# A change to a kernel

A Trainium2 kernel in Tile. Each change is traced through the code before it is run; then its result is given, and at the end why.

## The inputs

From the reference program:

~~~python
D_MODEL = 1024
BATCH = 1
SEQ = 1024
DEPTH = 2
GRID_W = 64
CTX_LEN = 256
MIX_WIDTH = D_MODEL
F_GROUPS = 4
F_CH = MIX_WIDTH // 2 // F_GROUPS
F_WIDTH = F_GROUPS * F_CH
H_DIFF = 4
DH = MIX_WIDTH // 2 // H_DIFF // 2
DV = 2 * DH
QK_WIDTH = H_DIFF * 2 * DH
ATT_WIDTH = H_DIFF * DV
F0 = 0
Q0 = F0 + F_WIDTH
K0 = Q0 + QK_WIDTH
V0 = K0 + QK_WIDTH
G0 = V0 + ATT_WIDTH
EVEN_IN = G0 + MIX_WIDTH
CONV_WIDTH = MIX_WIDTH
CONV_K = 3
ODD_IN = 4 * CONV_WIDTH
N_EVEN = (DEPTH + 1) // 2
N_ODD = DEPTH // 2
ROPE_BASE = 10000.0
Q_BLOCK = 128
EPS = 1e-6
ATTN_SCALE = DH ** -0.5
kernel_name = "hybrid_fourier_diffattn_shortconv_dit"
_drawn_inputs = setup_inputs
def setup_inputs(seed: int = 0) -> dict:
    key = jax.random.key(seed)
    ks = jax.random.split(key, 20)
    f32 = jnp.float32
    D = D_MODEL
    nrm = lambda k, shape, s: (jax.random.normal(k, shape, f32) * s)
    return {
        "x": nrm(ks[0], (BATCH, SEQ, D), 1.0),
        "c": nrm(ks[1], (BATCH, D), 1.0),
        "ctx": nrm(ks[2], (BATCH, CTX_LEN, D), 1.0),
        "c_ctx": nrm(ks[3], (D,), 1.0),
        "norm_g": 1.0 + nrm(ks[4], (DEPTH, D), 0.02),
        "ada_w": nrm(ks[5], (DEPTH, D, 3 * D), D ** -0.5),
        "ada_b": nrm(ks[6], (DEPTH, 3 * D), 0.01),
        "even_w_in": nrm(ks[7], (N_EVEN, D, EVEN_IN), D ** -0.5),
        "even_q_norm": 1.0 + nrm(ks[8], (N_EVEN, DH), 0.02),
        "even_k_norm": 1.0 + nrm(ks[9], (N_EVEN, DH), 0.02),
        "even_lambda_q1": nrm(ks[10], (N_EVEN, DH), 0.1),
        "even_lambda_k1": nrm(ks[11], (N_EVEN, DH), 0.1),
        "even_lambda_q2": nrm(ks[12], (N_EVEN, DH), 0.1),
        "even_lambda_k2": nrm(ks[13], (N_EVEN, DH), 0.1),
        "even_subln": 1.0 + nrm(ks[14], (N_EVEN, DV), 0.02),
        "even_w_out": nrm(ks[15], (N_EVEN, MIX_WIDTH, D), MIX_WIDTH ** -0.5),
        "odd_w_in": nrm(ks[16], (N_ODD, D, ODD_IN), D ** -0.5),
        "odd_conv_w": nrm(ks[17], (N_ODD, CONV_K, CONV_WIDTH), CONV_K ** -0.5),
        "odd_w_out": nrm(ks[18], (N_ODD, CONV_WIDTH, D), CONV_WIDTH ** -0.5),
    }
def setup_inputs(seed=0):
    import zlib
    import numpy as np
    out = dict(_drawn_inputs(seed))
    spreads = {}
    factors = {'even_q_norm': 8.0,
     'even_k_norm': 8.0,
     'even_lambda_q1': 8.0,
     'even_lambda_q2': 3.592,
     'even_subln': 7.583}
    for name, (base, spread) in spreads.items():
        noise = np.random.default_rng([zlib.crc32(name.encode()), seed]).standard_normal(out[name].shape)
        drawn = base * np.exp(spread * noise) if base else spread * noise
        out[name] = __import__('jax').numpy.asarray(drawn.astype(out[name].dtype))
    for name, factor in factors.items():
        out[name] = (out[name] * factor).astype(out[name].dtype)
    return out
~~~

## The kernel

This version passes the check below. Parts that the changes do not touch are left out, as marked.

~~~python
from contextlib import ExitStack
import numpy as np
import concourse.bass as bass
import concourse.tile as tile
from concourse import mybir
F32 = mybir.dt.float32
F32R = mybir.dt.float32r
AF = mybir.ActivationFunctionType
ALU = mybir.AluOpType
AX = mybir.AxisListType
PSUM = bass.MemoryType.PSUM
ENG = mybir.EngineType
MANUAL = {ENG.PE, ENG.DVE, ENG.Activation, ENG.Pool}
P = 128
D = 1024
DV = 128
T = 1024
TC = 256
KT = 8
NTC = TC // P
NK = NTC + T // P
NKEY = NK * P
NH = 4
EPS = 1e-6
LAM0 = 0.2
NB = 512
POOLK = 256
S_C, S_G, S_B, S_CW, S_SUB, S_QG, S_KG, S_L = 0, 16, 32, 80, 104, 105, 169, 233
S_N = 489
def block_kernel(tc, A):
# ... lines 31 to 33 left out
    def opn(name, side="left", space=None):
        kw = dict(name=name, bufs=1, side=side, reuse_waits="tile")
        if space is not None:
            kw["space"] = space
        cm = tc.tile_pool(**kw)
        pools[name] = (cm, cm.__enter__())
        return pools[name][1]
    def cls(*names):
        for n in names:
            pools.pop(n)[0].__exit__(None, None, None)
# ... lines 44 to 51 left out
    small = const.tile([P, S_N], F32, name="small")
    nc.sync.dma_start(out=small, in_=A["small"])
    cst = const.tile([P, 2 + P], F32, name="cst")
    nc.sync.dma_start(out=cst, in_=A["cst"])
    sel, ident = cst[:, 0:2], cst[:, 2:2 + P]
    ones = const.tile([P, P], F32, name="ones")
    nc.vector.memset(ones, 1.0)
    mhalf = const.tile([P, 8], F32, name="mhalf")
    nc.vector.memset(mhalf, -0.5)
    ones_dv = const.tile([P, 1], F32, name="ones_dv")
    nc.vector.memset(ones_dv, 1.0 / P)
    xs = [[None] * KT for _ in range(2)]
    def load_x(half):
        for k in range(KT):
            t = hp.tile([P, NB], F32, name="xt", tag="h", bufs=33)
            nc.sync.dma_start(out=t, in_=A["xT"][k, :, half * NB:(half + 1) * NB])
            xs[half][k] = t
    cs = const.tile([P, KT, 32], F32, name="cs")
    nc.vector.memset(cs, 0.0)
    nc.scalar.activation(
        out=cs[:, :, 0:2], in_=small[:, S_C:S_C + 16].rearrange("p (k r) -> p k r", r=2), func=AF.Silu)
    shiftc = [const.tile([P, KT, 2], F32, name=f"shift{L}") for L in range(2)]
    sc = [const.tile([P, KT, 2], F32, name=f"sc{L}") for L in range(2)]
    gate = [const.tile([P, KT], F32, name=f"gate{L}") for L in range(2)]
    bias1 = const.tile([P, 2, KT], F32, name="bias1")
# ... lines 77 to 79 left out
    def ada_load(L, j):
        ts = []
        for q in range(2):
            t = adap.tile([P, 4, NB], F32, name="ada_raw", bufs=3)
            nc.sync.dma_start(out=t, in_=A["ada"][L, j, q])
            ts.append(t)
        return ts
    def ada_half(ps, ts, kk):
        for i in range(4):
            nc.tensor.matmul(ps[32 * i:32 * i + 32, :], lhsT=cs[:, i + 4 * kk, :], rhs=ts[kk][:, i, :],
                             start=kk == 0, stop=kk == 1)
    def ada_mul(L, j, ts=None):
        ts = ts or ada_load(L, j)
        ps = pst.tile([P, NB], F32, name="ps_ada", tag="t", bufs=2)
        for kk in range(2):
            ada_half(ps, ts, kk)
        return ada_ev(ps)
    def ada_ev(ps):
        ev = post.tile([P, NB], F32, name="ada_ev", tag="o", bufs=3)
        nc.scalar.copy(out=ev, in_=ps)
        return ev
    def ada_col(L, j, ev):
        ps2 = pst.tile([P, 8], F32, name="ps_col", tag="t", bufs=2)
# ... lines 103 to 106 left out
        if j < 4:
# ... lines 108 to 114 left out
            nc.vector.tensor_tensor(
                out=sc[L][:, ks, :], in0=sc[L][:, ks, :],
                in1=small[:, S_G + 8 * L + 2 * j:S_G + 8 * L + 2 * j + 2].unsqueeze(2).broadcast_to([P, 2, 2]),
                op=ALU.mult)
        else:
            ks = slice(4 * (j - 4), 4 * (j - 4) + 4)
            nc.vector.tensor_tensor(
# ... lines 122 to 125 left out
    def wraw():
        if wsrc:
            raw = wp.tile([P, P * KT], F32, name="wraw", bufs=2)
            nc.sync.dma_start(out=raw, in_=wsrc.pop(0))
            wq.append(raw)
    def whalf(raw, w, c, eng):
        nc.scalar.copy(out=w[0][:, c], in_=raw[:, c])
        eng.tensor_tensor(out=w[1][:, c], in0=raw[:, c], in1=f32(w[0][:, c]), op=ALU.subtract)
    def wtiles():
        pool, nhi = wpools[0]
        wpools.append(wpools.pop(0))
        W.append(tuple(pool.tile([P, P * KT], F32R, name=q, bufs=nhi) for q in ("whi", "wlo")))
        return W[-1]
    def wnext(n=1, eng=nc.gpsimd):
        for _ in range(n):
            if not wq:
                return
            whalf(wq.pop(0), wtiles(), slice(0, P * KT), eng)
            wraw()
    def squares_sum(tiles, n, pool):
        a = [pool.tile([P, NB], F32, name="ssq", tag="th", bufs=2) for _ in range(2)]
        def step(k):
            dst = a[k % 2]
            if k < 2:
                nc.scalar.activation(out=dst[:, :n], in_=tiles[k], func=AF.Square)
            else:
                sq = pool.tile([P, NB], F32, name="sq", tag="o", bufs=3)
                nc.scalar.activation(out=sq[:, :n], in_=tiles[k], func=AF.Square)
                nc.vector.tensor_add(out=dst[:, :n], in0=dst[:, :n], in1=sq[:, :n])
            if k == KT - 1:
                nc.vector.tensor_add(out=a[0][:, :n], in0=a[0][:, :n], in1=a[1][:, :n])
        return step, a[0]
    def token_sums(a, n):
        ps = pst.tile([P, 8], F32, name="ps_ss", tag="t", bufs=2)
        for i in range(n // P):
            nc.tensor.matmul(ps[:, i:i + 1], lhsT=a[:, i * P:(i + 1) * P], rhs=ones[:, 0:1], start=True, stop=True)
        return ps
    def rms_diag(ps, n, pool, tag):
        nt = n // P
        rs = const.tile([P, 4], F32, name="rs", bufs=2)
        nc.vector.tensor_scalar(out=rs[:, :nt], in0=ps[:, :nt], scalar1=1.0 / D, scalar2=EPS,
                                op0=ALU.mult, op1=ALU.add)
        nc.gpsimd.tensor_tensor(out=rs[:, :nt], in0=rs[:, :nt], in1=mhalf[:, :nt], op=ALU.pow)
        dg = pool.tile([P, NB], F32, name="dg", tag=tag[0], bufs=tag[1])
        nc.vector.tensor_tensor(out=dg[:, :n].rearrange("p (t q) -> p t q", t=nt),
                                in0=ident.unsqueeze(1).broadcast_to([P, nt, P]),
                                in1=rs[:, :nt].unsqueeze(2).broadcast_to([P, nt, P]), op=ALU.mult)
        return dg
    def rms_rows(dg, n, pool, tag):
        psr = pst.tile([P, NB], F32, name="ps_r", tag="t", bufs=2)
        nc.tensor.matmul(psr[:, :n], lhsT=ones, rhs=dg[:, :n], start=True, stop=True)
        r = pool.tile([P, NB], F32, name="r", tag=tag[0], bufs=tag[1])
        nc.scalar.copy(out=r[:, :n], in_=psr[:, :n])
        return r
    def modulated(xs, n, L, ks, col, pool, tag, bufs, eng):
        hs = []
        for k in ks:
            x = xs[k]
            nc.vector.tensor_scalar(out=x, in0=x, scalar1=sc[L][:, k, col:col + 1],
                                    scalar2=shiftc[L][:, k, col:col + 1], op0=ALU.mult, op1=ALU.add)
            hi = pool.tile([P, n], F32R, name="hhi", tag=tag, bufs=bufs)
            nc.scalar.copy(out=hi, in_=x)
            hs.append((hi, pool.tile([P, n], F32R, name="hlo", tag=tag, bufs=bufs)))
        for k, (hi, lo) in zip(ks, hs):
            eng.tensor_tensor(out=lo, in0=xs[k], in1=f32(hi), op=ALU.subtract)
        return hs
    post = opn("post", "right")
    l2 = const.tile([P, 2], F32, name="l2")
    neglam = const.tile([P, 1], F32, name="neglam")
    g08 = const.tile([P, 1], F32, name="g08")
    def lam():
        lw = post.tile([P, 2, 64], F32, name="lw", tag="sqk", bufs=1)
        l4 = small[:, S_L:S_L + 256].rearrange("p (v d) -> p v d", v=4)
        nc.vector.tensor_mul(out=lw, in0=l4[:, 0:4:2, :], in1=l4[:, 1:4:2, :])
        nc.vector.tensor_reduce(out=l2, in_=lw, op=ALU.add, axis=AX.X)
        nc.scalar.activation(out=l2, in_=l2, func=AF.Exp)
        nc.vector.tensor_sub(out=neglam, in0=l2[:, 1:2], in1=l2[:, 0:1])
        nc.vector.tensor_scalar(out=neglam, in0=neglam, scalar1=-LAM0, scalar2=None, op0=ALU.add)
        nc.vector.tensor_scalar(out=g08, in0=small[:, S_SUB:S_SUB + 1], scalar1=1.0 - LAM0, scalar2=None,
                                op0=ALU.mult)
    gains = post.tile([P, 2, 64], F32, name="gains")
    nc.vector.tensor_scalar(out=gains[:, 0, :], in0=small[:, S_QG:S_QG + 64], scalar1=0.125, scalar2=None,
                            op0=ALU.mult)
    nc.vector.tensor_copy(out=gains[:, 1, :], in_=small[:, S_KG:S_KG + 64])
    kd = tc.dram_tile((2, 2 * NH, P, NK, P), F32, name="kd")
    qd = tc.dram_tile((2 * NH, P, KT, P), F32, name="qd")
    vd = tc.dram_tile((NH, P, NK, P), F32, name="vd")
    def proj_step(ps, tt, c, k):
        if tt < NTC:
            hh, hl = (a[:, tt * P:(tt + 1) * P] for a in HC[k])
        else:
            half, o = divmod(tt - NTC, 4)
            hh, hl = (a[:, o * P:(o + 1) * P] for a in H[half][k])
        whi, wlo = (w[:, (k % 2) * NB:(k % 2 + 1) * NB] for w in W[(0, 4, 8, 20)[c] + k // 2])
        nc.tensor.matmul(ps, lhsT=hh, rhs=whi, start=k == 0, stop=False)
        nc.tensor.matmul(ps, lhsT=hl, rhs=whi, start=False, stop=False)
        nc.tensor.matmul(ps, lhsT=hh, rhs=wlo, start=False, stop=k == KT - 1)
    jobs = []
    def tick():
        if jobs:
            jobs.pop(0)()
    def proj_tok(tt, c, at=()):
        ps = acc.tile([P, NB], F32, name="ps_tok", tag="acc", bufs=6)
        for k in range(KT):
            if k in at:
                tick()
            proj_step(ps, tt, c, k)
        return ps
    def qk_a(ps, w, tt):
        sq = post.tile([P, NB], F32, name="sqk", bufs=1)
        nc.scalar.activation(out=sq, in_=ps, func=AF.Square)
        s8 = post.tile([P, 8], F32, name="s8", bufs=2)
        nc.vector.tensor_reduce(out=s8, in_=sq.rearrange("p (a d) -> p a d", d=64), op=ALU.add, axis=AX.X)
        nc.gpsimd.tensor_scalar(out=s8, in0=s8, scalar1=1.0 / 64, scalar2=EPS, op0=ALU.mult, op1=ALU.add)
        nc.gpsimd.tensor_tensor(out=s8, in0=s8, in1=mhalf, op=ALU.pow)
        kn = post.tile([P, NB], F32, name="kn", bufs=2)
        k3 = kn.rearrange("p (a d) -> p a d", d=64)
        nc.vector.tensor_tensor(out=k3, in0=ps.rearrange("p (a d) -> p a d", d=64),
                                in1=s8.unsqueeze(2).broadcast_to([P, 8, 64]), op=ALU.mult)
        ctx_ = w == 1 and tt < NTC
        if not ctx_:
            t = tt - NTC
            t1, t2 = gt[w]
            o = post.tile([P, NB], F32, name="ko", tag="o", bufs=3)
            o5 = o.rearrange("p (a c s j) -> p a c s j", a=8, c=2, s=2)
            k5 = kn.rearrange("p (a c s j) -> p a c s j", a=8, c=2, s=2)
            g2 = t2[:, t, :].rearrange("p (c s j) -> p c s j", c=2, s=2)
            for s in range(2):
                nc.vector.tensor_tensor(out=o5[:, :, :, s, :], in0=k5[:, :, :, 1 - s, :],
                                        in1=g2[:, :, s, :].unsqueeze(1).broadcast_to([P, 8, 2, 16]), op=ALU.mult)
            nc.vector.tensor_tensor(out=k3, in0=k3, in1=t1[:, t:t + 1, :].broadcast_to([P, 8, 64]), op=ALU.mult)
        ods = []
        for b in range(2):
            od = post.tile([P, 4, 2, 64], F32, name="od", bufs=4)
            kb = k3[:, 4 * b:4 * b + 4, :]
            if ctx_:
                nc.vector.tensor_tensor(out=od[:, :, 0, :], in0=kb, op=ALU.mult,
                                        in1=gains[:, 1:2, :].broadcast_to([P, 4, 64]))
            else:
                ob = o.rearrange("p (a d) -> p a d", d=64)[:, 4 * b:4 * b + 4, :]
                nc.vector.tensor_add(out=od[:, :, 0, :], in0=ob, in1=kb)
            nc.scalar.copy(out=od[:, :, 1, :], in_=od[:, :, 0, :])
            ods.append(od)
        return ods, w, tt
    def qk_b(ods, w, tt):
        for b in range(2):
            jobs.append(lambda b=b: qk_t(ods[b], b, w, tt))
    def qk_t(od, b, w, tt):
        pt = pst.tile([P, NB], F32, name="ps_t", tag="t", bufs=2)
        for a in range(4):
            nc.tensor.transpose(pt[:, a * P:(a + 1) * P], od[:, a].rearrange("p r d -> p (r d)"), ident)
        th = post.tile([P, NB], F32R, name="th", tag="th", bufs=2)
        nc.scalar.copy(out=th, in_=pt)
        ab = slice(4 * b, 4 * b + 4)
        v = lambda t: t.rearrange("p (a d) -> p a d", a=4)
        if w == 1:
            tl = post.tile([P, NB], F32R, name="tl", tag="tl", bufs=2)
            nc.vector.tensor_sub(out=tl, in0=pt, in1=f32(th))
            nc.sync.dma_start(out=kd[0, ab, :, tt, :].rearrange("a p d -> p a d"), in_=v(f32(th)))
            nc.sync.dma_start(out=kd[1, ab, :, tt, :].rearrange("a p d -> p a d"), in_=v(f32(tl)))
        else:
            nc.vector.tensor_sub(out=th[64:128, :], in0=pt[64:128, :], in1=f32(th[64:128, :]))
            nc.sync.dma_start(out=qd[ab, :, tt - NTC, :].rearrange("a p d -> p a d"), in_=v(f32(th)))
    man = tc.manual_schedule(engines=MANUAL)
    man.__enter__()
    wsrc += [A["wtok"][c, q] for c in range(3) for q in range(4)] + [A["wg"][f] for f in range(KT)] \
        + [A["wtok"][3, q] for q in range(4)]
    HC = [None] * KT
    H = [[None] * KT for _ in range(2)]
    rope = wp.tile([P, 2, KT, 64], F32, name="rope", tag="whi", bufs=6)
    load_x(0)
    araw = ada_load(0, 0)
    wraw()
    xc = []
    for k in range(KT):
        t = hcp.tile([P, TC], F32, name="xc", tag="hc", bufs=17)
        nc.sync.dma_start(out=t, in_=A["ctxT"][k])
        xc.append(t)
    first = [2, 3, 4, 5, 0, 1]
    accs = [acc.tile([P, NB], F32, name="ps_tok", tag="acc", bufs=6) for _ in first]
    fins = []
    gt = {}
    V, G = nc.vector, nc.gpsimd
    def scale_rows(x, r, n, eng=nc.vector):
        for t in x:
            eng.tensor_tensor(out=t, in0=t, in1=r[:, :n], op=ALU.mult)
    def mod_x(j, half, eng=nc.vector):
        ks = (2 * j, 2 * j + 1)
        H[half][2 * j:2 * j + 2] = modulated(xs[half], NB, 0, ks, 0, hp, "h", 33, eng)
    def mod_c(j):
        HC[2 * j:2 * j + 2] = modulated(xc, TC, 0, (2 * j, 2 * j + 1), 1, hcp, "hc", 17, G)
    def steps(j, *tiles):
        for i in tiles:
            for k in (2 * j, 2 * j + 1):
                proj_step(accs[i], first[i], 0, k)
    def diag(ps, n):
        return rms_diag(ps, n, post, ("sqk", 1))
    def ada_ps():
        return pst.tile([P, NB], F32, name="ps_ada", tag="t", bufs=2)
    def warm(n):
        for _ in range(n):
            nc.tensor.matmul(accs[5][:, :P], lhsT=ones, rhs=ones, start=True, stop=True)
    def rope_gains(w):
        t1 = post.tile([P, KT, 64], F32, name=f"gt1_{w}")
        G.tensor_tensor(out=t1, in0=rope[:, 0], in1=gains[:, w:w + 1, :].broadcast_to([P, KT, 64]), op=ALU.mult)
        t2 = post.tile([P, KT, 64], F32, name=f"gt2_{w}")
        o4 = t2.rearrange("p t (c s j) -> p t c s j", c=2, s=2)
        i4 = rope[:, 1].rearrange("p t (c s j) -> p t c s j", c=2, s=2)
        g4 = gains[:, w, :].rearrange("p (c s j) -> p c s j", c=2, s=2)
        for s in range(2):
            for c in range(2):
                G.tensor_tensor(out=o4[:, :, c, s, :], in0=i4[:, :, c, s, :],
                                in1=g4[:, c, 1 - s, :].unsqueeze(1).broadcast_to([P, KT, 16]), op=ALU.mult)
        gt[w] = (t1, t2)
    def mod_x1(ks):
        for k in ks:
            t = xs[1][k]
            V.scalar_tensor_tensor(out=t, in0=t, scalar=sc[0][:, k, 0:1], in1=r1, op0=ALU.mult, op1=ALU.mult)
            hi = hp.tile([P, NB], F32R, name="hhi", tag="h", bufs=33)
            nc.scalar.activation(out=hi, in_=t, func=AF.Identity, bias=shiftc[0][:, k, 0:1])
            H[1][k] = hi, hp.tile([P, NB], F32R, name="hlo", tag="h", bufs=33)
        for k in ks:
            hi, lo = H[1][k]
            V.scalar_tensor_tensor(out=lo, in0=xs[1][k], scalar=shiftc[0][:, k, 0:1], in1=f32(hi), op0=ALU.add,
                                   op1=ALU.subtract)
    WARM = (0, 0, 0)
    HA, HB = slice(0, NB), slice(NB, 2 * NB)
    sq0, a0 = squares_sum(xs[0], NB, post)
    for k in range(KT):
        sq0(k)
    warm(WARM[0])
    ps = token_sums(a0, NB)
    psa = ada_ps()
    ada_half(psa, araw, 0)
    warm(WARM[1])
    d0 = diag(ps, NB)
    raw, w = wq.pop(0), wtiles()
    whalf(raw, w, HA, G)
    r0 = rms_rows(d0, NB, post, ("tl", 2))
    scale_rows(xs[0][0:2], r0, NB)
    ada_half(psa, araw, 1)
    sqc, ac = squares_sum(xc, TC, post)
    for k in range(4):
        sqc(k)
    ev = ada_ev(psa)
    warm(WARM[2])
    ada_col(0, 0, ev)
    mod_x(0, 0)
    whalf(raw, w, HB, G)
    for j in (1, 2):
        araw = [ada_load(0, j)] if j == 1 else araw + [ada_load(0, j)]
        wraw()
    for k in range(4, 8):
        sqc(k)
    rc = None
    for j in range(4):
        steps(j, 0, 1)
        if j == 0:
            psc = token_sums(ac, TC)
            dc = diag(psc, TC)
            scale_rows(xs[0][2:4], r0, NB)
            steps(j, 2)
        if j < 3:
            psa = ada_ps()
            a = araw.pop(0)
            ada_half(psa, a, 0)
            ada_half(psa, a, 1)
            ev = ada_ev(psa)
            raw, w = wq.pop(0), wtiles()
            whalf(raw, w, HA, G)
            whalf(raw, w, HB, G)
        if j == 0:
            araw.append(ada_load(0, 3))
            wraw()
            rc = rms_rows(dc, TC, post, ("tl", 2))
            scale_rows(xc[0:2], rc, TC)
            mod_c(0)
            steps(j, 3)
        elif j < 3:
            steps(j, 2)
        if j == 1:
            load_x(1)
            nc.sync.dma_start(out=rope, in_=A["rope"])
            wraw()
            wraw()
        if j < 3:
            ada_col(0, j + 1, ev)
            mod_x(j + 1, 0)
            scale_rows(xc[2 * j + 2:2 * j + 4], rc, TC)
            mod_c(j + 1)
            if j < 2:
                scale_rows(xs[0][2 * j + 4:2 * j + 6], r0, NB)
        if j == 2:
            steps(j, 3, 4, 5)
            sq1, a1 = squares_sum(xs[1], NB, post)
            for k in range(KT):
                sq1(k)
        elif j == 3:
            steps(j, 2)
            ps1 = token_sums(a1, NB)
            d1 = diag(ps1, NB)
            steps(j, 3)
            r1 = rms_rows(d1, NB, post, ("tl", 2))
            rope_gains(1)
            for i in range(4):
                mod_x1((2 * i, 2 * i + 1))
            steps(j, 4, 5)
        else:
            steps(j, *((4, 5) if j == 0 else (3, 4, 5)))
    man.__exit__(None, None, None)
    man = tc.manual_schedule(engines={ENG.PE})
    man.__enter__()
    rope_gains(0)
    lam()
    adas = [(0, 4), (0, 5)] + [(1, j) for j in range(6)]
    evs = []
    alds = [ada_load(*adas[0])]
    def ada_m():
        if adas:
            L, j = adas.pop(0)
            evs.append((L, j, ada_mul(L, j, alds.pop())))
            if adas:
                alds.append(ada_load(*adas[0]))
    def ada_c():
        if evs:
            ada_col(*evs.pop())
    wnext(2)
    for i, tt in enumerate(first):
        qk_b(*qk_a(accs[i], 1, tt))
    for tt in range(len(first), NK):
        qk_b(*qk_a(proj_tok(tt, 0, (4, 7)), 1, tt))
    wnext(2)
    for tt in range(NK):
        if tt == 1:
            wnext(2)
        jobs.insert(1, (ada_m, ada_c)[tt % 2])
        ps = proj_tok(tt, 1, (1, 3, 5, 7))
        v = post.tile([P, NB], F32, name="vo", tag="o", bufs=3)
        nc.scalar.copy(out=v, in_=ps)
        nc.sync.dma_start(out=vd[:, :, tt, :].rearrange("h p d -> p h d"),
                          in_=v.rearrange("p (h d) -> p h d", h=NH))
    wnext(2)
    for tt in range(NTC, NK):
        if tt == NTC + 1:
            wnext(2)
        if len(fins) > 1:
            qk_b(*fins.pop(0))
        jobs.insert(1, (ada_m, ada_c)[tt % 2])
        fins.append(qk_a(proj_tok(tt, 2, (1, 3, 5, 7)), 0, tt))
    wnext(3)
    sgd = tc.dram_tile((KT, P, T), F32, name="sgd")
    def proj_feat(w, rhs, half, at=()):
        ps = acc.tile([P, NB], F32, name="ps_feat", tag="acc", bufs=6)
        whi, wlo = w
        for k in range(KT):
            if k in at:
                tick()
            a, b = whi[:, k * P:(k + 1) * P], wlo[:, k * P:(k + 1) * P]
            nc.tensor.matmul(ps, lhsT=a, rhs=rhs[half][k][0], start=k == 0, stop=False)
            nc.tensor.matmul(ps, lhsT=a, rhs=rhs[half][k][1], start=False, stop=False)
            nc.tensor.matmul(ps, lhsT=b, rhs=rhs[half][k][0], start=False, stop=k == KT - 1)
        return ps
    def gate_tile(f, pool, bufs=2, at=()):
        w = W[12 + f]
        for half in range(2):
            ps = proj_feat(w, H, half, at)
            s = pool.tile([P, NB], F32, name="sg_o", tag="o", bufs=bufs)
            nc.scalar.activation(out=s, in_=ps, func=AF.Silu)
            nc.sync.dma_start(out=sgd[f, :, half * NB:(half + 1) * NB], in_=s)
    for i in range(2):
        qk_b(*fins.pop(0))
    jobs.insert(2, ada_m)
    jobs.append(ada_c)
    gate_tile(0, post, 3, (1, 3, 5, 7))
    while adas or evs or jobs:
        if not jobs:
            jobs += [ada_c, ada_m]
        tick()
    cls("post", "hc", "ada")
    fod = tc.dram_tile((4, P, T), F32, name="fod")
    ftab = opn("ftab", "right")
    tabs = ftab.tile([P, 4, 4, NB], F32R, name="tabs")
    for i in range(4):
        nc.gpsimd.dma_start(out=tabs[:, i], in_=A["dft"][i])
    ftx = ftab.tile([P, NB + 2], F32R, name="ftx")
    nc.gpsimd.dma_start(out=ftx, in_=A["dftx"])
    zodd, alt = ftx[:, 0:NB], ftx[:, NB:NB + 2]
    cht = ftab.tile([P, 4, P], F32R, name="cht")
    nc.gpsimd.dma_start(out=cht, in_=A["dftc"])
    ge = opn("ge", "right")
    for f in range(1, KT):
        wnext()
        gate_tile(f, ge)
    wnext(4)
    EO = [ftab.tile([P, 4, NB], F32R, name=f"eo{i}") for i in range(4)]
    for n in range(4):
        psa = proj_tok(NTC + n, 3)
        a = ge.tile([P, NB], F32, name="fa", bufs=2)
        nc.scalar.copy(out=a, in_=psa)
        psb = proj_tok(NTC + n + 4, 3)
        for i, op in enumerate((ALU.add, ALU.subtract)):
            e = ge.tile([P, NB], F32, name=f"fe{i}", bufs=1)
            nc.vector.tensor_tensor(out=e, in0=a, in1=psb, op=op)
            nc.scalar.copy(out=EO[2 * i][:, n, :], in_=e)
            nc.vector.tensor_sub(out=EO[2 * i + 1][:, n, :], in0=e, in1=f32(EO[2 * i][:, n, :]))
    cls("h", "w")
    wp = opn("w")
    wpools = [wp]
    del W[:]
    wsrc += [A["wo0"][f] for _ in range(2) for f in range(KT)]
    def w0next(n=1, eng=nc.gpsimd):
        for _ in range(n):
            if wq:
                raw = wq.pop(0)
                w = []
                for i in range(2):
                    src = raw[:, i * NB:(i + 1) * NB]
                    o = wp.tile([P, 2, NB], F32R, name="wop", bufs=4)
                    nc.scalar.copy(out=o[:, 0, :], in_=src)
                    eng.tensor_tensor(out=o[:, 1, :], in0=src, in1=f32(o[:, 0, :]), op=ALU.subtract)
                    w.append(o)
                W.append(w)
                wraw()
    wraw()
    wraw()
    ap_ = opn("at")
    fev = opn("fev", "right")
    def split(pool, src, n, name, bufs=1):
        hi = pool.tile([P, n], F32R, name=name + "h", bufs=bufs)
        nc.scalar.copy(out=hi, in_=src)
        lo = pool.tile([P, n], F32R, name=name + "l", bufs=bufs)
        nc.vector.tensor_sub(out=lo, in0=src, in1=f32(hi))
        return hi, lo
    def fft_a(g):
        cs_ = slice(g * P, (g + 1) * P)
        pc = acc.tile([P, NB], F32, name="ps_gc", tag="acc", bufs=6)
        ps = acc.tile([P, NB], F32, name="ps_gs", tag="acc", bufs=6)
        p5 = pst.tile([P, 8], F32, name="ps_g5", tag="t", bufs=2)
        for i, (pp, th, tl) in enumerate(((pc, 0, 1), (ps, 2, 3))):
            for n in range(4):
                xh, xl = EO[2 * i][:, n, cs_], EO[2 * i + 1][:, n, cs_]
                nc.tensor.matmul(pp, lhsT=xh, rhs=tabs[:, th, n], start=n == 0, stop=False)
                nc.tensor.matmul(pp, lhsT=xh, rhs=tabs[:, tl, n], start=False, stop=False)
                nc.tensor.matmul(pp, lhsT=xl, rhs=tabs[:, th, n], start=False, stop=i == 1 and n == 3)
                if i == 0:
                    nc.tensor.matmul(p5[:, 0:2], lhsT=xh, rhs=alt, start=n == 0, stop=False)
                    nc.tensor.matmul(p5[:, 0:2], lhsT=xl, rhs=alt, start=False, stop=n == 3)
            if i == 0:
                nc.tensor.matmul(pp, lhsT=EO[2][:, 0, cs_], rhs=zodd, start=False, stop=False)
                nc.tensor.matmul(pp, lhsT=EO[3][:, 0, cs_], rhs=zodd, start=False, stop=True)
        ch, cl = split(fev, pc, NB, "gc", 2)
        sh, sl = split(fev, ps, NB, "gs", 2)
        dh, dl = split(fev, p5[:, 0:2], 2, "g5", 2)
        return g, sgs[g], ch, cl, sh, sl, dh, dl
    def fft_b(g, sg, ch, cl, sh, sl, dh, dl):
        p6 = pst.tile([P, 8], F32, name="ps_f5", tag="t", bufs=2)
        mid = fev.tile([P, 2], F32, name="mid", bufs=2)
        pe, po = (pst.tile([P, NB], F32, name=n, tag="t", bufs=2) if g == 3 else
                  acc.tile([P, NB], F32, name=n, tag="acc", bufs=6) for n in ("ps_fe", "ps_fo"))
        for pp, a, b, i, n in ((p6, dh, dl, 0, 2), (pe, ch, cl, 0, NB), (po, sh, sl, 2, NB)):
            nc.tensor.matmul(pp[:, :n], lhsT=cht[:, i], rhs=a, start=True, stop=False)
            nc.tensor.matmul(pp[:, :n], lhsT=cht[:, i + 1], rhs=a, start=False, stop=False)
            nc.tensor.matmul(pp[:, :n], lhsT=cht[:, i], rhs=b, start=False, stop=True)
            if n == 2:
                nc.vector.tensor_copy(out=mid, in_=p6[:, 0:2])
        e = fev.tile([P, NB], F32, name="fee", bufs=1)
        nc.scalar.copy(out=e, in_=pe)
        fo = fev.tile([P, T], F32, name="fo", bufs=3)
        nc.vector.tensor_sub(out=fo[:, 0:NB], in0=e, in1=po)
        nc.vector.tensor_add(out=fo[:, NB:T], in0=e, in1=po)
        nc.vector.tensor_copy(out=fo[:, NB:NB + 1], in_=mid[:, 0:1])
        for h in range(2):
            (nc.gpsimd if g == 3 else nc.vector).tensor_tensor(
                out=fo[:, h * NB:(h + 1) * NB], in0=fo[:, h * NB:(h + 1) * NB], in1=sg[h], op=ALU.mult)
        nc.gpsimd.dma_start(out=fod[g], in_=fo)
    sgs = []
    for g, slot in enumerate(((ge, "o", 2), (ge, "fa", 2), (ge, ("fe0", "fe1"), 1), (ge, "o", 2))):
        sgs.append([])
        for h in range(2):
            tag = slot[1] if g != 2 else slot[1][h]
            t = slot[0].tile([P, NB], F32, name="sgf", tag=tag, bufs=slot[2])
            nc.sync.dma_start(out=t, in_=sgd[g, :, h * NB:(h + 1) * NB])
            sgs[g].append(t)
    prev = fft_a(0)
    for g in range(1, 4):
        cur = fft_a(g)
        fft_b(*prev)
        prev = cur
    man.__exit__(None, None, None)
    man = tc.manual_schedule(engines=MANUAL)
    man.__enter__()
    fft_b(*prev)
    nc.scalar.activation(out=l2[:, 0:1], in_=ones[:, 0:1], func=AF.Exp)
    cls("acc", "fev", "ge", "ftab")
    sco = opn("sco", space=PSUM)
    yao = opn("yao", "right")
    pp = opn("pp", "right")
    av = opn("av", "right")
    Yh, Yl = [[None] * KT for _ in range(2)], [[None] * KT for _ in range(2)]
    CH = ((0, 512), (512, 512), (1024, 256))
    S = [sco.tile([P, 3 * NB], F32, name=f"S{m}") for m in range(2)]
    NG = 2 * NH
    NQ = 4 * NG
    preps, tiles, z0s, groups = {}, {}, {}, {}
    def att_prep(h, q):
        v = ap_.tile([P, NKEY], F32, name="v", bufs=2)
        ks, qs, loads = [], [], []
        for m in range(2):
            a = 2 * h + m
            qq = ap_.tile([P, T], F32R, name="qq", bufs=4)
            kk = [ap_.tile([P, NKEY], F32R, name=n, bufs=4) for n in ("kh", "kl")]
            for t, src in ((qq, qd[a]), (kk[0], kd[0, a]), (kk[1], kd[1, a])):
                loads.append(lambda t=t, src=src: q.dma_start(out=f32(t), in_=src.rearrange("p t d -> p (t d)")))
            ks.append(kk)
            qs.append(qq)
        loads.append(lambda: q.dma_start(out=v, in_=vd[h].rearrange("p t d -> p (t d)")))
        preps[h] = (ks, qs, v)
        return loads
    def score(i, m):
        ks, qs, _ = preps[i // 8]
        q = qs[m][:, (i % 8) * P:(i % 8 + 1) * P]
        for c0, cn in CH:
            kc = slice(c0, c0 + cn)
            nc.tensor.matmul(S[m][:, kc], lhsT=q, rhs=ks[m][0][:, kc], start=True, stop=False)
            nc.tensor.matmul(S[m][:, kc], lhsT=q, rhs=ks[m][1][:, kc], start=False, stop=True)
    def rowmax(i, m):
        nm = av.tile([P, 1], F32, name=f"nm{m}", bufs=2)
        nc.vector.tensor_reduce(out=nm, in_=S[m][:, :NKEY], op=ALU.max, axis=AX.X, negate=True)
        tiles[i, m, "nm"] = nm
    def expo(i, m):
        p = (pp, av)[m].tile([P, NKEY], F32, name=f"p{m}", bufs=(4, 2)[m])
        if m == 0:
            if i % 4 == 0:
                z0s[i // 4] = av.tile([P, 4], F32, name="z0", bufs=3)
            z = z0s[i // 4][:, i % 4:i % 4 + 1]
        else:
            z = av.tile([P, 1], F32, name="z1", bufs=2)
        nc.scalar.activation(out=p, in_=S[m][:, :NKEY], func=AF.Exp, bias=tiles.pop((i, m, "nm")), accum_out=z)
        tiles[i, m] = (p, z)
    def combine(i):
        p0, z0 = tiles[i, 0]
        p1, z1 = tiles.pop((i, 1))
        c = av.tile([P, 1], F32, name="cc", bufs=2)
        nc.vector.reciprocal(out=c, in_=z1)
        nc.vector.scalar_tensor_tensor(out=c, in0=c, scalar=neglam, in1=z0, op0=ALU.mult, op1=ALU.mult)
        ks = slice(NKEY - POOLK, NKEY)
        if POOLK:
            nc.gpsimd.tensor_tensor(out=p1[:, ks], in0=p1[:, ks], in1=c.broadcast_to([P, POOLK]), op=ALU.mult)
# ... lines 674 to 677 left out
    def turn(i, c):
        n = min(4, NK - 4 * c)
        pt = pst.tile([P, NB], F32, name="ps_t", tag="t", bufs=2)
        p0 = tiles[i, 0][0]
        for j in range(n):
            k = 4 * c + j
            nc.tensor.transpose(pt[:, j * P:(j + 1) * P], p0[:, k * P:(k + 1) * P], ident)
        at = av.tile([P, NB], F32, name="aT", bufs=4)
        nc.scalar.copy(out=at[:, :n * P], in_=pt[:, :n * P])
        groups[i, c] = at
    def values(i):
        g, j = divmod(i, 4)
        v = preps[i // 8][2]
        ps = pst.tile([P, NB], F32, name="ps_av", tag="t", bufs=2)[:, :P]
# ... lines 692 to 694 left out
        if j == 0:
            o = av.tile([P, 4, P], F32, name="o", bufs=2)
            ss = av.tile([P, 4], F32, name="ss", bufs=2)
            sg = av.tile([P, NB], F32, name="sga", bufs=2)
# ... lines 699 to 702 left out
    def squares(i):
        g, j = divmod(i, 4)
        o, ss, _ = groups[g, "f"]
        sq = av.tile([P, P], F32, name="osq", bufs=1)
        nc.scalar.activation(out=sq, in_=o[:, j, :], func=AF.Square, accum_out=ss[:, j:j + 1])
    def fin_a(g, eng=nc.gpsimd):
        o, ss, _ = groups[g, "f"]
        z0 = z0s.pop(g)
        nc.gpsimd.tensor_tensor(out=z0, in0=z0, in1=z0, op=ALU.mult)
        nc.gpsimd.tensor_scalar(out=z0, in0=z0, scalar1=EPS, scalar2=None, op0=ALU.mult)
        nc.gpsimd.tensor_scalar(out=ss, in0=ss, scalar1=1.0 / DV, scalar2=None, op0=ALU.mult)
        nc.gpsimd.tensor_tensor(out=ss, in0=ss, in1=z0, op=ALU.add)
        nc.gpsimd.tensor_tensor(out=ss, in0=ss, in1=mhalf[:, 0:4], op=ALU.pow)
        eng.tensor_tensor(out=o, in0=o, in1=ss.unsqueeze(2).broadcast_to([P, 4, P]), op=ALU.mult)
    def fin_b(g):
        f, half = NH + g // 2, g % 2
        o, _, sg = groups.pop((g, "f"))
        pt = pst.tile([P, NB], F32, name="ps_o", tag="t", bufs=2)
        for j in range(4):
            nc.tensor.transpose(pt[:, j * P:(j + 1) * P], o[:, j, :], ident)
        y = av.tile([P, NB], F32, name="y", bufs=1)
        nc.vector.scalar_tensor_tensor(out=y, in0=pt, scalar=g08, in1=sg, op0=ALU.mult, op1=ALU.mult)
        yh = yao.tile([P, NB], F32R, name="yh", tag="y", bufs=16)
        nc.scalar.copy(out=yh, in_=y)
        yl = yao.tile([P, NB], F32R, name="yl", tag="y", bufs=16)
        nc.gpsimd.tensor_tensor(out=yl, in0=y, in1=f32(yh), op=ALU.subtract)
        Yh[half][f], Yl[half][f] = yh, yl
    def y0(half):
        for k in range(KT):
            Y[half][k] = (Yh[half][k], Yl[half][k])
    def proj_feat2(w, half, at={}):
        ps = acc.tile([P, NB], F32, name="ps_feat", tag="acc", bufs=6)
        for k in range(KT):
            if k in at:
                at[k]()
            a, b = (w[k // 4][:, i, (k % 4) * P:(k % 4 + 1) * P] for i in range(2))
            nc.tensor.matmul(ps, lhsT=a, rhs=Y[half][k][0], start=k == 0, stop=False)
            nc.tensor.matmul(ps, lhsT=a, rhs=Y[half][k][1], start=False, stop=False)
            nc.tensor.matmul(ps, lhsT=b, rhs=Y[half][k][0], start=False, stop=k == KT - 1)
        return ps
    def fo_load(half, pool, tag, bufs, ypool, ytag):
        src, ys = {}, {}
        for g2 in (0, 2):
            st = pool.tile([P, T], F32, name="src", tag=tag, bufs=bufs)
            yt = [ypool.tile([P, T], F32R, name="yfo", tag=ytag, bufs=4) for _ in range(2)]
            for j in range(2):
                src[g2 + j] = st[:, j * NB:(j + 1) * NB]
                ys[g2 + j] = [t[:, j * NB:(j + 1) * NB] for t in yt]
                nc.sync.dma_start(out=src[g2 + j], in_=fod[g2 + j, :, half * NB:(half + 1) * NB])
        return half, src, ys
    def fo_split(half, src, ys, g, eng):
        yh, yl = ys[g]
        if eng is nc.gpsimd:
            eng.tensor_copy(out=yh, in_=src[g])
        else:
            nc.scalar.copy(out=yh, in_=src[g])
        eng.tensor_tensor(out=yl, in0=src[g], in1=f32(yh), op=ALU.subtract)
        Yh[half][g], Yl[half][g] = yh, yl
# ... lines 761 to 799 left out
    Y = [[None] * KT for _ in range(2)]
# ... lines 801 to 815 left out
    def out0(half, f, ps):
        hs = hsl[half]
        xr = mp.tile([P, NB], F32, name="xr", bufs=2)
        nc.sync.dma_start(out=xr, in_=A["xT"][f, :, hs])
        if half == 0:
            x1.append(halves(xp.tile([P, T], F32, name="x1", tag="x1", bufs=KT)))
# ... lines 822 to 827 left out
        else:
            s = mp.tile([P, NB], F32, name="x1sq", bufs=1)
            nc.scalar.activation(out=s, in_=t, func=AF.Square)
            nc.vector.tensor_add(out=ssq[half], in0=ssq[half], in1=s)
    def stats1(half):
        return rms_diag(token_sums(ssq[half], NB), NB, mp, ("xr", 2))
    def part(src, pool, tag, bufs, eng):
        o = pool.tile([P, 2, NB], F32R, name=tag, bufs=bufs)
        nc.scalar.copy(out=o[:, 0, :], in_=src)
        eng.tensor_tensor(out=o[:, 1, :], in0=src, in1=f32(o[:, 0, :]), op=ALU.subtract)
        return o
    def mod1(half, ks, r):
        for k in ks:
            t = x1[k][half]
            nc.vector.tensor_mul(out=t, in0=t, in1=r)
            nc.scalar.activation(out=t, in_=t, func=AF.Identity, scale=sc[1][:, k, 0:1], bias=shiftc[1][:, k, 0:1])
# ... lines 844 to 849 left out
    ssq = [mp.tile([P, NB], F32, name="x1ss", bufs=2) for half in range(2)]
# ... lines 851 to 853 left out
    BSRC = {1: 0, 2: 2, 3: 3, 4: 2, 5: 0, 6: 0, 7: 1}
    def bop(p, x, k, eng=None, tt=True):
        q = [*x[k], *x[k + 4 if p not in (1, 5) else k]]
        if tt:
            i = {5: (0, 1, 0), 7: (1, 1, 3), 6: (0, 3, 0), 4: (2, 2, 0)}.get(p)
            if i:
                nc.vector.tensor_tensor(out=q[i[0]], in0=q[i[1]], in1=q[i[2]], op=ALU.subtract)
        B[p][k] = part(q[BSRC[p]], hA if p < 3 else hB, f"B{p}", 4, eng or nc.vector)
    B = {i: [None] * 4 for i in range(1, 8)}
    w2 = opn("w2")
    wpools[:] = [wp, wp, wp, wp, w2, w2]
    raws, wops, done = {}, {}, set()
    NGR = 20
    def wload(g):
        if g < NGR:
            raws[g] = []
            for i in range(2):
                pool = (wp, w2)[g % 2]
                t = pool.tile([P, KT * P], F32, name="wraw", bufs=2)
                if g < 16:
                    nc.sync.dma_start(out=t, in_=A["wodd"][g // 2, ((1, 2), (3, 0))[g % 2][i]])
                else:
                    nc.sync.dma_start(out=t, in_=A["wo1"][2 * (g - 16) + i])
                raws[g].append(t)
    def wop(g, p, eng=None):
        lo, hi = slice(0, NB), slice(NB, T)
        a, b = raws[g]
        tt = lambda out, x, y, op: nc.gpsimd.tensor_tensor(out=out, in0=x, in1=y, op=op)
        if p == 1:
            src = a[:, lo]
        elif p == 2:
            src = a[:, hi]
        elif p == 5:
            src = w2.tile([P, NB], F32, name="s1", bufs=1)
# ... lines 888 to 890 left out
            if (g, 2) in done:
                tt(a[:, hi], a[:, hi], a[:, lo], ALU.subtract)
        elif p == 6:
            src = a[:, lo]
        elif p == 7:
            src = b[:, lo]
        elif p == 4:
            src = b[:, hi]
        else:
            src = a[:, hi]
        pool = wpools[0]
        wpools.append(wpools.pop(0))
        wops[g, p] = part(src, pool, "wop", 4 if pool is wp else 2,
                         eng or (nc.gpsimd if p in (4, 7) else nc.vector))
        if p == 2 and (g, 5) in done:
            tt(a[:, hi], a[:, hi], a[:, lo], ALU.subtract)
# ... lines 907 to 910 left out
    def product(g, p, mid=None, later=False):
# ... lines 912 to 914 left out
        if start:
            banks[g, bank] = acc.tile([P, NB], F32, name="ps" + bank, bufs={"X": 3, "Y": 2, "Z": 1}[bank])
        ps, w = banks[g, bank], wops.pop((g, p))
        for k in range(4):
# ... lines 919 to 924 left out
            nc.tensor.matmul(ps, lhsT=b, rhs=x[:, 0, :], start=False, stop=k == 3,
                             skip_group_check=more)
        fin = finish1 if g < 16 else finish2
        if later:
            return lambda: fin(g, p)
# ... lines 930 to 932 left out
    def finish1(g, p):
        ct, gated = divmod(g, 2)
        X, Y_, Z = (banks.get((g, i)) for i in "XYZ")
        if p == 1:
            if g == 1:
                us[g] = [mp.tile([P, NB], F32, name="y", tag="x1ss", bufs=2) for _ in range(2)]
            else:
                us[g] = halves(xp.tile([P, T], F32, name="y", tag="x1", bufs=KT) if gated else
                               cp.tile([P, T], F32, name="u", bufs=1))
        h0, h1 = us[g]
        if p == 1:
            nc.scalar.copy(out=h0, in_=X)
        elif p == 2:
            nc.vector.tensor_tensor(out=h0, in0=h0, in1=Z, op=ALU.add)
            if gated:
                nc.scalar.activation(out=h0, in_=h0, func=AF.Silu)
        elif p == 6:
            nc.scalar.copy(out=h1, in_=X)
        elif p == 7:
            c = part22[g] = mp.tile([P, NB], F32, name="c22", tag="xr", bufs=2)
            nc.scalar.copy(out=c, in_=X)
            nc.vector.tensor_tensor(out=c, in0=c, in1=Y_, op=ALU.add)
        elif p == 4:
            nc.vector.tensor_tensor(out=h0, in0=h0, in1=X, op=ALU.mult)
        elif p == 3:
            nc.vector.tensor_tensor(out=h1, in0=h1, in1=Y_, op=ALU.add)
            if gated:
# ... lines 960 to 963 left out
    def conv(ct, u, y):
        cw = [small[:, S_CW + 3 * ct + i:S_CW + 3 * ct + i + 1] for i in range(3)]
        terms = (((0, 1, 0, 0, 511), (2, 0, 0, 1, 511), (2, 511, 1, 0, 1)),
                 ((0, 0, 0, 511, 1), (0, 1, 1, 2, 510), (0, 511, 1, 0, 1), (2, 2, 1, 1, 510), (2, 0, 1, 511, 1)))
        for half in range(2):
            v = mp.tile([P, NB], F32, name="v", tag=("r", "x1sq")[half], bufs=1)
            nc.vector.tensor_scalar(out=v, in0=u[half], scalar1=cw[1], scalar2=None, op0=ALU.mult)
            for i, d, h, q, n in terms[half]:
                nc.vector.scalar_tensor_tensor(out=v[:, d:d + n], in0=u[h][:, q:q + n], scalar=cw[i],
                                               in1=v[:, d:d + n], op0=ALU.mult, op1=ALU.add)
            nc.vector.tensor_mul(out=y[half], in0=y[half], in1=v)
        ysd.append(y)
    xres = {}
    def finish2(g, p):
        f = 2 * (g - 16)
        X, Y_, Z = (banks.get((g, i)) for i in "XYZ")
        def take(ps, i, q):
            if q not in xres:
                pool, tag, bufs = slots[q[0] - f][q[1]]
                xr = xres[q] = pool.tile([P, NB], F32, name="out", tag=tag, bufs=bufs)
                nc.sync.dma_start(out=xr, in_=x1d[q[0], :, hsl[q[1]]])
            xr = xres[q]
            nc.vector.scalar_tensor_tensor(out=xr, in0=ps, scalar=gate[1][:, q[0]:q[0] + 1], in1=xr, op0=ALU.mult,
                                           op1=ALU.add)
            if i:
                nc.sync.dma_start(out=A["out"][q[0], :, hsl[q[1]]], in_=xr)
        if p == 1:
            take(X, 0, (f, 0))
        elif p == 2:
            take(Z, 1, (f, 0))
        elif p == 6:
            take(X, 0, (f, 1))
        elif p == 7:
            take(X, 0, (f + 1, 1))
            take(Y_, 1, (f + 1, 1))
        elif p == 4:
            take(X, 1, (f + 1, 0))
        elif p == 3:
            take(Y_, 1, (f, 1))
    order = [(0, 1), (0, 2), (1, 1), (1, 2), (0, 5), (1, 5), (0, 6), (1, 6), (0, 7), (1, 7), (0, 4), (0, 3)]
# ... lines 1004 to 1011 left out
    for half in range(2):
        y0(half)
        for f in range(KT):
# ... lines 1015 to 1019 left out
            if pend:
                ps = pend.pop(0)
            else:
                ps = proj_feat2(W[half * KT + f], half)
            if half == 1 and f == KT - 1:
# ... lines 1025 to 1043 left out
    slots = (((xp, "x1", KT), (mp, "xr", 2)), ((mp, "r", 1), (cp, "u", 1)))
    LEAD = 5
    wop(1, 5)
    late = {}
    def stats_mid():
        late["dg"] = stats1(1)
    def rows_mid():
        late["r"] = rms_rows(late["dg"], NB, mp, ("r", 1))
    V, G = nc.vector, nc.gpsimd
    scm = lambda k: sc[1][:, k, 0:1]
    shm = lambda k: shiftc[1][:, k, 0:1]
    def scaled(k):
        t = x1[k][1]
        V.scalar_tensor_tensor(out=t, in0=t, scalar=scm(k), in1=late["r"], op0=ALU.mult, op1=ALU.mult)
    def less(k, out, a, b):
        V.scalar_tensor_tensor(out=out, in0=a, scalar=shm(k), in1=b, op0=ALU.add, op1=ALU.subtract)
    def hi(p, k):
        o = B[p][k] = hB.tile([P, 2, NB], F32R, name=f"B{p}", bufs=4)
        nc.scalar.copy(out=o[:, 0, :], in_=x1[k + 4 * (BSRC[p] // 2)][BSRC[p] % 2])
    def lo(p, k, eng):
        o = B[p][k]
        eng.tensor_tensor(out=o[:, 1, :], in0=x1[k + 4 * (BSRC[p] // 2)][BSRC[p] % 2], in1=f32(o[:, 0, :]),
                          op=ALU.subtract)
    def shifted(k):
        scaled(k + 4)
        t = x1[k + 4][1]
        nc.scalar.activation(out=t, in_=t, func=AF.Identity, bias=shm(k + 4))
    def t1(k):
        less(k, x1[k][0], x1[k][1], x1[k][0])
        hi(5, k)
    def t2(k):
        V.tensor_sub(out=x1[k][0], in0=x1[k + 4][1], in1=x1[k][0])
        hi(6, k)
    def t3(k):
        less(k, x1[k][1], x1[k][1], x1[k + 4][1])
        hi(7, k)
    def t4(k):
        V.tensor_sub(out=x1[k + 4][0], in0=x1[k + 4][0], in1=x1[k][0])
        hi(4, k)
# ... lines 1083 to 1115 left out
    for n, (g, p) in enumerate(order):
        if n < 12:
            continue
        while wn < min(n + LEAD + 1, len(order)):
            wop(*order[wn])
            wn += 1
# ... lines 1122 to 1133 left out
_PERM = np.concatenate([np.arange(512), [512], np.arange(1023, 512, -1)])
def _hi(a):
    a = np.ascontiguousarray(a, np.float32)
    b = a.view(np.uint32)
    r = (b + 0x7FF + ((b >> 12) & 1)) & np.uint32(0xFFFFF000)
    return r.astype(np.uint32).view(np.float32)
def _split(a):
    h = _hi(a)
    return h, _hi((a - h).astype(np.float32))
def _constants():
# ... lines 1144 to 1157 left out
    C, S = np.cos(ang), np.sin(ang)
# ... lines 1159 to 1200 left out
def kernel(**inputs):
# ... lines 1202 to 1205 left out
    for name, a in _layout(inputs).items():
        arrays[f"in_{name}_dram"] = a
        A[name] = nc.dram_tensor(f"in_{name}_dram", a.shape, mybir.dt.from_np(a.dtype), kind="ExternalInput").ap()
    A["out"] = nc.dram_tensor("out_0_dram", (KT, P, T), F32, kind="ExternalOutput").ap()
# ... lines 1210 to 1217 left out
~~~

## The check

Each version is built for the chip and then run in the instruction-level simulator with its race detector on. The run must end, and the outputs must be finite and agree with the reference within bounds. A version can fail by a data race, a semaphore race, a deadlock, NaN or inf, wrong values, a read of memory that it has not written, or a refusal by the build. The simulator fills memory that was never written with NaN and refuses most reads of bytes that still belong to an earlier tile. Tile gives a tile its slot at its first write; tiles of one tag take their slots in the order in which the code first writes them, while other ready work may be reordered; a deadlock over slots is found when the kernel is built.

## Change 1, to the kernel above

~~~diff
--- before.py
+++ after.py
@@ -385,6 +385,10 @@
             dc = diag(psc, TC)
             scale_rows(xs[0][2:4], r0, NB)
             steps(j, 2)
+        if j == 2:
+            sq1, a1 = squares_sum(xs[1], NB, post)
+            for k in range(KT):
+                sq1(k)
         if j < 3:
             psa = ada_ps()
             a = araw.pop(0)
@@ -416,20 +420,16 @@
             if j < 2:
                 scale_rows(xs[0][2 * j + 4:2 * j + 6], r0, NB)
         if j == 2:
-            steps(j, 3, 4, 5)
-            sq1, a1 = squares_sum(xs[1], NB, post)
-            for k in range(KT):
-                sq1(k)
-        elif j == 3:
-            steps(j, 2)
+            steps(j, 3, 4)
             ps1 = token_sums(a1, NB)
             d1 = diag(ps1, NB)
-            steps(j, 3)
+            steps(j, 5)
             r1 = rms_rows(d1, NB, post, ("tl", 2))
+        elif j == 3:
             rope_gains(1)
             for i in range(4):
                 mod_x1((2 * i, 2 * i + 1))
-            steps(j, 4, 5)
+            steps(j, 2, 3, 4, 5)
         else:
             steps(j, *((4, 5) if j == 0 else (3, 4, 5)))
     man.__exit__(None, None, None)
@@ -453,12 +453,13 @@
     for i, tt in enumerate(first):
         qk_b(*qk_a(accs[i], 1, tt))
     for tt in range(len(first), NK):
-        qk_b(*qk_a(proj_tok(tt, 0, (4, 7)), 1, tt))
+        qk_b(*qk_a(proj_tok(tt, 0, (4, 7) if tt > len(first) else ()), 1, tt))
     wnext(2)
     for tt in range(NK):
         if tt == 1:
             wnext(2)
-        jobs.insert(1, (ada_m, ada_c)[tt % 2])
+        if tt:
+            jobs.insert(1, (ada_c, ada_m)[tt % 2])
         ps = proj_tok(tt, 1, (1, 3, 5, 7))
         v = post.tile([P, NB], F32, name="vo", tag="o", bufs=3)
         nc.scalar.copy(out=v, in_=ps)
@@ -470,7 +471,7 @@
             wnext(2)
         if len(fins) > 1:
             qk_b(*fins.pop(0))
-        jobs.insert(1, (ada_m, ada_c)[tt % 2])
+        jobs.insert(1, (ada_c, ada_m)[tt % 2])
         fins.append(qk_a(proj_tok(tt, 2, (1, 3, 5, 7)), 0, tt))
     wnext(3)
     sgd = tc.dram_tile((KT, P, T), F32, name="sgd")
~~~

### Trace

**Step 1. The hunks.**
- Hunk 1: at the head of `j == 2`, `squares_sum(xs[1], NB, post)` plus eight `sq1(k)` (tags `th` bufs 2 and `o` bufs 3; ACT squares, DVE adds).
- Hunk 2: the old squares block is removed. `steps(2, 3, 4)`, `token_sums(a1)`, `diag`, `steps(2, 5)` and `rms_rows` now run at `j == 2` (pst tag `t`, `rs`, `sqk`, `tl`). At `j == 3`, `rope_gains(1)` and `mod_x1` precede `steps(3, 2, 3, 4, 5)`.
- Hunk 3: the projection at `tt == 6` makes no ticks. In the V loop nothing is inserted at `tt == 0`, then `ada_m` at odd and `ada_c` at even `tt`.
- Hunk 4: the same parity swap in the Q loop.

**Step 2. Are all projection steps still made once?** At j=2: `steps(j, 0, 1)`, then `steps(j, 2)` through `elif j < 3`, then 3, 4, then 5. At j=3: 0, 1, then 2, 3, 4, 5. Every accumulator gets k=4,5 and k=6,7 in rising order, so `start=k == 0` and `stop=k == KT - 1` hold. The operands for j=3 are W[3], H[0][6..7] and HC[6..7]; all three are made in the `j < 3` parts of j=2. None of `first` (2,3,4,5,0,1) reads H[1], so placing `mod_x1` earlier in the code supplies or removes nothing there.

**Step 3. Can `sq1` at the head of j=2 wait for something behind it?** ACT, DVE, PE and Pool are in code order here. ACT needs xs[1], loaded at j=1. Tag `h` has written 8 (xs[0]) + 4 + 4 = 16 tiles by then; `load_x(1)` makes 24 of 33, so no slot wait.

On the sync queue, ahead of it stands `ada_load(0, 3)`, tiles 7 and 8 of `ada_raw` with bufs 3. Tile 8 needs tile 5, which is the first tile of load (0,2), read by `ada_half` at j=1. That is before j=2 on PE. Behind it stand the rope load and two `wraw`. The sixth raw needs raw 4 consumed, and raw 4 is consumed by `whalf` at j=2, after `sq1`. That DMA comes after `load_x(1)` in the code, and `sq1` does not read it. No cycle arises.

**Step 4. Slots for `sq1`.** The `th` slots belonged to the two context sums; the last read is `token_sums(ac, TC)` at j=0. Tag `o`: the last `ev` before is j=1's, read by `ada_col(0, 2, ev)` at j=1. The six `sq` tiles rotate as DVE adds, and those adds now precede the DVE part of j=2, which they do not need. The `ev` of j=2 comes after them in both code and ACT order. These close.

**Step 5. PSUM tag `t` at j=2.** Tiles in order: psa, ps_col, ps1, psr. psa is freed by the copy in `ada_ev`; ps_col by the evacuations in `ada_col` (partly left out), which are in the code before ps1 is used. ps1 is read by DVE in `rms_diag`, Pool does the pow into `rs`, and DVE makes dg. PE meanwhile runs `steps(j, 5)`, which needs nothing from that chain. psr then waits for dg and has a slot. Two transient tiles plus six accumulators make eight banks, as before.

**Step 6. Does r1 overwrite a row scale still in use?** `tl` has bufs 2: r0, rc, then r1. r0's last read is `scale_rows(xs[0][6:8])` under `if j < 2` at j=1; rc's is `xc[6:8]` at j=2, before `rms_rows(d1, ...)`. So r1 finds a free slot and destroys nothing. `rs` (bufs 2) reuses d0's, and `sqk` (bufs 1) reuses dc's, read by the psr matmul at j=0. `mod_x1` reads r1 at j=3, after its assignment, and squares of xs[1] precede its in-place change. Settled by program order and the tile dependencies.

**Step 7. How many transposes are pending?** Positions 0..5 add jobs t0..t11. Old: tt=6..9 ran eight jobs (t0..t7). New: tt=6 runs none, tt=7,8,9 run six (t0..t5), leaving 14. Position i writes two `od` of 4, so it needs position i-2 transposed. `kn` (bufs 2) of position i needs od of i-2, hence position i-4 transposed. The accumulator for V tile tt needs position 4+tt drained, hence position tt transposed. At V tt=0 three positions are done against one needed; at tt=1, jobs 0..9, five positions. tt=6..9 need at most positions below 0. No stall.

**Step 8. Can `ada_m` strand the `o` and `t` tags?** This is the sharp spot, since `ada_ev` needs an `o` slot, whose `ko` owners need od slots, which later transposes free.
Old: tt=0 runs t8, ada_m, t9, t10; tt=1 runs t11, ada_c. `o` order is ko7, ko8, ko9, ev. ev needs ko7 released, so od 15 written, so od 11 transposed (t11). ps_ada meanwhile keeps one `t` slot. With strict alternation t10 would be stuck, yet that version passes. Slots come from a free pool, so t10 takes the slot t9 gave back, and ada_c follows t11 exactly.
New: tt=0 runs t6..t9. tt=1 runs t10, ada_m, t11, t12. tt=2 runs t13, ada_c, t14, t15. `o` order is now ko9, vo0, ev. vo0 needs ko7 (t11). ev needs ko8, that is od 17, that is t13; or vo0's slot after its DMA. t11, t12 and t13 use the other `t` slot, and ada_c stands just after t13. PE never waits on a job behind it.

**Step 9. Middle and last trips.** tt=3: t16, ada_m, t17, t18. tt=4: t19, ada_c. From tt=5 `jobs` is empty, `insert(1, ...)` appends, and one tick runs it. `ada_m` runs at 1,3,5,7,9 (five); `ada_c` at 2,4,6,8 (four). At Q tt=2 the fifth `ada_c` runs; then m at 3,5,7 and c at 4,6,8. Eight pairs for eight entries of `adas`; the call at 9 finds it empty. `evs` never holds two, so `evs.pop()` pairs correctly, and `alds.pop()` finds its load.

**Step 10. Q loop slots.** At tt=5, jobs are t(3,0), ada_m, t(3,1). ev needs ko of tt=2 released; its od needed no transposes from the Q tiles. At tt=6 the ada_c reads ev after t(4,0). At tt=7 ev follows ko6 and needs ko4, whose od needed tile 2's transposes, done at tt=4. No cycle. At tt=9→Q tt=2, ev holds one `o` slot while vo9 rotates through slots freed by DMA stores.

**Step 11. Weighing.** No new operand kinds appear, and all orders are carried by tile dependencies, so a race has no source. The riskiest access is `ada_ev`'s `o` slot at V tt=1, with `ada_col` waiting on it in PE order; `jobs.insert(1, (ada_c, ada_m)[tt % 2])` places that wait right after t13, the transpose which frees it. The remaining doubt is a slot cycle at build. The forecast is that the version passes.

Verdict before the run: it passes the check (chance of passing: 88 in 100).

### Result

The version passed the check.

## Why change 1 passed

A near version deadlocked:

~~~text
DeadlockException: Deadlock detected!
Tile ada_raw_1265 (needed by I-1266, InstDMACopy from kernel.py::84) is waiting for a slot of tag 'ada_raw' (without tag= or offset=, a tile's tag is its name) of pool 'ada' (bufs=3); all of that tag's slots are held by ada_raw_1108, ada_raw_1110, ada_raw_1263.
Tile wraw_1637 (needed by I-1638, InstDMACopy from kernel.py::129) is waiting for a slot of tag 'wraw' (without tag= or offset=, a tile's tag is its name) of pool 'w' (bufs=2); all of that tag's slots are held by wraw_1156, wraw_1162.
[cut]
~~~

From that version to this one:

~~~diff
--- before.py
+++ after.py
@@ -459,5 +459,6 @@
         if tt == 1:
             wnext(2)
-        jobs.insert(1, (ada_m, ada_c)[tt % 2])
+        if tt:
+            jobs.insert(1, (ada_c, ada_m)[tt % 2])
         ps = proj_tok(tt, 1, (1, 3, 5, 7))
         v = post.tile([P, NB], F32, name="vo", tag="o", bufs=3)
@@ -471,5 +472,5 @@
         if len(fins) > 1:
             qk_b(*fins.pop(0))
-        jobs.insert(1, (ada_m, ada_c)[tt % 2])
+        jobs.insert(1, (ada_c, ada_m)[tt % 2])
         fins.append(qk_a(proj_tok(tt, 2, (1, 3, 5, 7)), 0, tt))
     wnext(3)
~~~

The tightest place is the `o` slot of `ada_ev`, read by `ada_col` in PE code order. Because the projection at `tt == 6` makes no ticks, t6 to t19 are still pending when the V loop starts.

Near version: tt=0 runs t6, `ada_m`, t7, t8, and tt=1 runs t9, `ada_c`. The `o` order is ko7, ko8, ko9, ev (bufs 3), so ev needs ko7 released. That needs od 15 written, and `od` has bufs 4, so it needs t11. t11 stands behind `ada_c`: a cycle.

This version: tt=1 runs t10, `ada_m`, t11, t12, and tt=2 runs t13, `ada_c`. ev now follows vo0 and needs at most ko8, od 17, hence t13, which `jobs.insert(1, (ada_c, ada_m)[tt % 2])` and `if tt:` place just ahead of `ada_c`.

The message does not name the PE pair, but it fits. Likely ada_raw_1108 and 1110 are load (0, 5), unread because the `ada_m` of tt=2 is behind the stuck `ada_c`, while 1263 and 1265 are load (1, 0). wraw_1156 and 1162, six ids apart, are likely the refills of `wnext(2)` at `tt == 1`.

The rule (PE kept in code order, slots granted in first-write order) comes from the code and the stated Tile behaviour.

On a chip. No chip run of this version is shown, and a pass in the simulator leaves that open.

The trace in hindsight. The forecast was right. Step 8 decided it: ev needs ko8, od 17, t13, and `ada_c` comes just after. Steps 7 and 9 supply its job counts, which recount correctly.

Step 10 is false twice. "At tt=5 ... ev needs ko of tt=2 released": the order is ko2, ev of tt=3, ko3, ko4, ev of tt=5, so the third tile back is the ev of tt=3. "At tt=7 ev follows ko6 and needs ko4": the third back is the ev of tt=5, read by `ada_c` at tt=6. Its conclusion of no cycle stands.

Step 5 leaned on the partly left-out `ada_col`. The pass settles the doubt about a slot cycle at build.

To carry over. When ticks are removed from a queue of PE jobs kept in code order, recount for each inserted job whose PE instructions wait on a slot, or read a tile that waits on one (here `ada_c`, which reads ev), which transpose must free that slot, and check that this transpose is issued before it.
